# A change to a kernel

A Trainium2 kernel in raw Bass for eight cores. Each change is traced through the code before it is run; then its result is given, and at the end why.

## The inputs

From the reference program:

~~~python
D_MODEL = 1024
BATCH = 16
SEQ = 2048
DEPTH = 1
HEAD_DIM = 64
DIFF_HEADS = 4
DIFF_VDIM = 2 * HEAD_DIM
DIL_HEADS = 8
DIL_CONFIGS = ((128, 1), (512, 4), (2048, 16))
DIFF_WIDTH = DIFF_HEADS * DIFF_VDIM
DIL_WIDTH = DIL_HEADS * HEAD_DIM
MIX_WIDTH = DIFF_WIDTH + DIL_WIDTH
DIFF_QK_COLS = DIFF_HEADS * 2 * HEAD_DIM
IN_COLS = 2 * DIFF_QK_COLS + DIFF_WIDTH + 3 * DIL_WIDTH
D_FF = 2816
ROPE_THETA = 500000.0
ROPE_DIM = HEAD_DIM // 4
BLOCK = 128
EPS = 1e-5
def setup_inputs(seed: int = 0) -> dict:
    key = jax.random.key(seed)
    ks = jax.random.split(key, 20)
    f32 = jnp.float32
    def nrm(k, shape, scale):
        return jax.random.normal(k, shape, f32) * scale
    def gain(k, shape):
        return 1.0 + 0.02 * jax.random.normal(k, shape, f32)
    return {
        "x": jax.random.normal(ks[0], (BATCH, SEQ, D_MODEL), f32),
        "positions": jnp.broadcast_to(jnp.arange(SEQ, dtype=jnp.int32), (BATCH, SEQ)),
        "ffn1_norm": gain(ks[1], (DEPTH, D_MODEL)),
        "ffn1_gate": nrm(ks[2], (DEPTH, D_MODEL, D_FF), D_MODEL ** -0.5),
        "ffn1_up": nrm(ks[3], (DEPTH, D_MODEL, D_FF), D_MODEL ** -0.5),
        "ffn1_down": nrm(ks[4], (DEPTH, D_FF, D_MODEL), D_FF ** -0.5),
        "mix_norm": gain(ks[5], (DEPTH, D_MODEL)),
        "w_in": nrm(ks[6], (DEPTH, D_MODEL, IN_COLS), D_MODEL ** -0.5),
        "lambda_q1": nrm(ks[7], (DEPTH, HEAD_DIM), 0.1),
        "lambda_k1": nrm(ks[8], (DEPTH, HEAD_DIM), 0.1),
        "lambda_q2": nrm(ks[9], (DEPTH, HEAD_DIM), 0.1),
        "lambda_k2": nrm(ks[10], (DEPTH, HEAD_DIM), 0.1),
        "subln_gain": gain(ks[11], (DEPTH, DIFF_VDIM)),
        "w_out": nrm(ks[12], (DEPTH, MIX_WIDTH, D_MODEL), MIX_WIDTH ** -0.5),
        "ffn2_norm": gain(ks[13], (DEPTH, D_MODEL)),
        "ffn2_gate": nrm(ks[14], (DEPTH, D_MODEL, D_FF), D_MODEL ** -0.5),
        "ffn2_up": nrm(ks[15], (DEPTH, D_MODEL, D_FF), D_MODEL ** -0.5),
        "ffn2_down": nrm(ks[16], (DEPTH, D_FF, D_MODEL), D_FF ** -0.5),
        "final_norm": gain(ks[17], (D_MODEL,)),
    }
~~~

## The kernel

This version passes the check below. Parts that the changes do not touch are left out, as marked.

~~~python
import math
from contextlib import ExitStack
import numpy as np
import ml_dtypes
import concourse.bass as bass
import concourse.mybir as mybir
from concourse.bass_utils import run_bass_kernel_spmd
F32 = mybir.dt.float32
BF16 = mybir.dt.bfloat16
I32 = mybir.dt.int32
ALU = mybir.AluOpType
AF = mybir.ActivationFunctionType
# ... lines 13 to 16 left out
S = 2048
# ... lines 18 to 23 left out
GROUP_OF = [g for g, grp in enumerate(GROUPS) for _ in grp]
NHEAD = 3
FFN_ORDER = [(c, tq) for tq in range(4) for c in range(NHEAD)] + [(c, tq) for c in range(NHEAD, NCH) for tq in range(4)]
FFN_POS = {ct: i for i, ct in enumerate(FFN_ORDER)}
# ... lines 28 to 39 left out
NU = 8
PRE = 20
class Step:
    def __init__(self, u, kind, qt, m):
        self.u, self.kind, self.qt, self.m = u, kind, qt, m
        if kind == "A":
            self.jj = max(0, m - 4 * qt)
            self.width = 512 - 128 * self.jj
            self.masked = m >= 4 * qt
        else:
            self.blocks = dil_blocks(kind, qt)
            self.width = 128 * len(self.blocks)
            self.masked = True
        self.last = kind == "A" and m == 4 * qt + 3
def dil_blocks(kind, qt):
    if kind == "d1":
        return [(512 * qt + 128 * j, 512 * qt + 128 * j, 1, 4 * qt + j, j) for j in range(4)]
    if kind == "b1":
        return [(512 * qt + 128 * (j - 1), 512 * qt + 128 * j, 1, 4 * qt + j - 1, j) for j in range(4) if 4 * qt + j > 0]
    if kind == "d4":
        return [(512 * qt + r, 512 * qt + r, 4, 4 * qt + r, r) for r in range(4)]
    if kind == "b4":
        return [(512 * (qt - 1) + r, 512 * qt + r, 4, 4 * (qt - 1) + r, r) for r in range(4)]
    return [(4 * qt + r, 4 * qt + r, 16, 4 * qt + r, 4 * qt + r) for r in range(4)]
STEPS = []
UNIT0 = []
for _u in range(NU):
    UNIT0.append(len(STEPS))
    if _u < 4:
        STEPS += [Step(_u, "A", _t, _m) for _t in range(4) for _m in range(4 * _t + 4)]
    else:
        STEPS += [Step(_u, "d16", _g, 0) for _g in range(4)]
        for _t in range(4):
            STEPS += [Step(_u, _k, _t, 0) for _k in (("d1", "b1", "d4", "b4") if _t else ("d1", "b1", "d4"))]
            STEPS[-1].last = True
UNIT0.append(len(STEPS))
NS = len(STEPS)
LAG = 3
def running(flags):
    out = [0]
    for f in flags:
        out.append(out[-1] + int(f))
    return out
# ... lines 83 to 127 stand in the diff
    def din(name, shape, dt=F32):
        return nc.dram_tensor(name, list(shape), dt, kind="ExternalInput").ap()
    x_in = din("x", [NSEQ, S, D])
    pos_in = din("positions", [NSEQ, S], I32)
    g_ffn1 = din("ffn1_norm", [1, D])
    w1g = din("ffn1_gate", [D, DFF])
    w1u = din("ffn1_up", [D, DFF])
    w1d = din("ffn1_down", [DFF, D])
    g_mix = din("mix_norm", [1, D])
# ... lines 137 to 152 left out
    w_in_v = w_in.rearrange("(dc p) f -> p dc f", p=128)
# ... lines 154 to 158 left out
    hT = sb("hT", [128, 8, S], BF16)
# ... lines 160 to 163 left out
    ident = sb("ident", [128, 128], BF16)
# ... lines 165 to 171 left out
    gcol = sb("gcol", [128, 1], F32)
# ... lines 173 to 190 left out
    V1 = U16[:, 8192:12320].rearrange("p (s b c) -> p s b c", s=2, b=16)
    mixT = U16[:, 12320:28704].rearrange("p (s t) -> p s t", s=8)
    am = U16[:, 28704:30752].bitcast(F32).rearrange("p (k j c) -> p k j c", k=2, j=4)
    rb = U16[:, 28704:30752].bitcast(F32).rearrange("p (k t) -> p k t", k=2)
    an = U16[:, 30752:31776].rearrange("p (k j c) -> p k j c", k=2, j=4)
    QK = U16[:, 33824:42016].rearrange("p (s t) -> p s t", s=4)
    CS = U16[:, 42016:44064].rearrange("p (s t) -> p s t", s=2)
    RR = U16[:, 44064:46112].rearrange("p (s t) -> p s t", s=2)
    win = U16[:, 46112:52256].rearrange("p (s c f) -> p s c f", s=6, c=8)
# ... lines 200 to 208 left out
    pall = es.enter_context(nc.psum_tensor("pall", [128, 8, 512], F32))
    pb = [pall[:, i, :] for i in range(8)]
    pt = [[pb[i].bitcast(BF16) for i in two] for two in ((0, 1), (2, 3), (2, 3))]
    pt7 = pb[7].bitcast(BF16)
# ... lines 213 to 222 left out
    d_win = [sem(f"d_win{i}") for i in range(6)]
# ... lines 224 to 231 left out
    pe_u, pe_s, pe_av, pe_o = sem("pe_u"), sem("pe_s"), sem("pe_av"), sem("pe_o")
# ... lines 233 to 236 left out
    act_pj = sem("act_pj")
    dve_init, dve_hb, dve_hT = sem("dve_init"), sem("dve_hb"), sem("dve_hT")
    dve_aT, dve_y, dve_rt, dve_o, dve_os = sem("dve_aT"), sem("dve_y"), sem("dve_rt"), sem("dve_o"), sem("dve_os")
    dve_one, dve_tt, dve_ro, dve_m = sem("dve_one"), sem("dve_tt"), sem("dve_ro"), sem("dve_m")
    dve_rd, dve_t, dve_q, dve_ss, dve_x = sem("dve_rd"), sem("dve_t"), sem("dve_q"), sem("dve_ss"), sem("dve_x")
    pool_an = sem("pool_an")
    def use_count(s, n):
        return s * NUSE + n + 1
    def item_made(s, u, k):
        return use_count(s, USE_ITEM[12 * u + k])
# ... lines 247 to 253 stand in the diff
    def values_done(s, i):
        return s * VALUES[NS] + VALUES[i + 1]
    def of_parity(s, u):
        return s * 4 + u // 2 + 1
    def dil_of_parity(s, u):
        return s * 2 + (u - 4) // 2 + 1
    GATHERS, SCATTERS = 20, 4
    block = es.enter_context(nc.Block())
    def sp_gain(e, tn):
# ... lines 263 to 269 left out
    def sp_gather(e, s, u, qk):
        par = u % 2
        for hf in range(2):
            ts = slice(hf * 1024, (hf + 1) * 1024)
            r0 = 64 * hf + 32 * qk
            e.dma_start(out=RR[r0:r0 + 32, 0, :], in_=QK[48:80, 2 * par + qk, ts]).then_inc(d_ga[par], 16)
            for k in range(4):
                p0 = 48 + 8 * (k ^ 1)
                e.dma_start(out=RR[r0 + 8 * k:r0 + 8 * k + 8, 1, :],
                            in_=QK[p0:p0 + 8, 2 * par + qk, ts]).then_inc(d_ga[par], 16)
    def sp_unit(e, s, u):
# ... lines 281 to 283 left out
        e.wait_ge(act_pj, item_done(s, u, 3))
        sp_gather(e, s, u, 0)
        e.wait_ge(act_pj, item_done(s, u, 7))
        sp_gather(e, s, u, 1)
        e.wait_ge(dve_ro, 6 * (s * NU + u + 1))
        for hf in range(2):
            for qk in range(2):
                r0 = 64 * hf + 32 * qk
                e.dma_start(out=QK[48:80, 2 * par + qk, hf * 1024:(hf + 1) * 1024],
                            in_=RR[r0:r0 + 32, 0, :]).then_inc(d_sc[par], 16)
        if u >= 4:
            e.wait_ge(act_pj, item_done(s, u, 11))
            e.dma_start(out=v_dram[par].rearrange("(b i) c -> i b c", i=128), in_=V1[:, par, :, 0:128]).then_inc(d_vs[par], 16)
# ... lines 297 to 300 left out
            if u >= 6:
                e.wait_ge(pe_av, values_done(s, UNIT0[u - 1] - 1))
# ... lines 303 to 307 left out
    def _(e):
        sp_x(e, 0, 0)
        e.dma_start(out=ident[:], in_=c_ident).then_inc(d_ident, 16)
# ... lines 311 to 315 left out
        for i, lap in enumerate((lq1, lk1, lq2, lk2)):
            e.dma_start(out=lamt[:, i, :], in_=lap.partition_broadcast(128)).then_inc(d_lam, 16)
        e.dma_start(out=gcol[:], in_=subln.rearrange("o e -> e o")).then_inc(d_lam, 16)
# ... lines 319 to 321 left out
        for s in range(NSEQ):
# ... lines 323 to 332 left out
            for u in range(NU):
                sp_unit(e, s, u)
            e.wait_ge(pe_u, item_made(s, NU - 1, 11))
            sp_gain(e, 3 * s + 2)
            e.wait_ge(dve_ro, 6 * NU * (s + 1))
            e.dma_start(out=gain_f, in_=g_fin.partition_broadcast(128)).then_inc(d_gain_f, 16)
            for b in range(12, 16):
                e.wait_ge(pe_av, values_done(s, UNIT0[7 if b < 14 else 8] - 1))
# ... lines 341 to 354 left out
    def pool_gate_up(e, f, c):
        wg_v, wu_v = (w.rearrange("(dc p) f -> p dc f", p=128) for w in ffn_w[f % 2][0:2])
        cs = slice(c * 128, (c + 1) * 128)
        held = ring_before(f, c, 3)
        if held:
            e.wait_ge(pe_gate, held[0] * NIT + FFN_POS[held[1], 3] + 1)
        e.dma_start(out=wg_r[:, c % 3], in_=wg_v[:, :, cs]).then_inc(d_wg[c % 3], 16)
        if held:
            e.wait_ge(pe_up, held[0] * NIT + FFN_POS[held[1], 3] + 1)
        e.dma_start(out=wu_r[:, c % 3], in_=wu_v[:, :, cs]).then_inc(d_wu[c % 3], 16)
    def pool_down(e, f, c):
        held = ring_before(f, c, 6)
        if held:
            e.wait_ge(pe_down, (held[0] * NG + GROUP_OF[held[1]] + 1) * 32)
        e.dma_start(out=wd_r[:, c % 6], in_=ffn_w[f % 2][2][c * 128:(c + 1) * 128, :]).then_inc(d_wd[c % 6], 16)
    def pool_ffn_head(e, f):
        if f % 2:
            e.wait_ge(pe_av, VALUES[NS] * (f // 2 + 1))
# ... lines 373 to 382 left out
    def pool_win(e, s, u):
        cols = (128 * u, 512 + 128 * u, 1024 + 128 * u) if u < 4 else tuple(1536 + 512 * k + 128 * (u - 4) for k in range(3))
        for k, col in enumerate(cols):
            n = 3 * u + k
            if u >= 2:
                e.wait_ge(pe_u, item_made(s, u - 2, 4 * k + 3))
            e.dma_start(out=win[:, n % 6], in_=w_in_v[:, :, col:col + 128]).then_inc(d_win[n % 6], 16)
    def pool_scale(e, s, t):
        tg, k = 16 * s + t, t % 2
        e.wait_ge(act_r4, tg + 1)
        if t >= 2:
            e.wait_ge(pe_u, use_count(s, USE_TURN[t - 2]))
        e.tensor_tensor(out=an[:, k], in0=am[:, k], in1=rs4[:, k, :].unsqueeze(2).to_broadcast([128, 4, 128]),
                        op=ALU.mult).then_inc(pool_an, 1)
    def pool_mixer(e, s):
        for u in range(NU):
            if u + 2 < NU:
# ... lines 400 to 403 left out
        e.wait_ge(pe_u, item_made(s, NU - 1, 11))
        for j in range(4, 8):
            e.dma_start(out=wout[1][:, j - 4, :], in_=w_out[j * 128:(j + 1) * 128, :]).then_inc(d_wout, 16)
        e.wait_ge(pe_s, s * NS + UNIT0[NU - 1])
# ... lines 408 to 410 left out
    def _(e):
# ... lines 412 to 421 left out
    def pe_turn(e, tn, t):
# ... lines 423 to 428 left out
        else:
            if tn % 3 == 2:
                e.wait_ge(act_e, NS * (tn // 3 + 1))
            elif tn % 3 == 1:
                e.wait_ge(dve_aT, (2 * (tn // 3) + 1) * NIT)
            elif tn > 0:
                e.wait_ge(act_silu, 2 * (tn // 3) * NIT)
        for dc in range(8):
            ins = e.transpose(pt[tn % 3][k][:, dc * 128:(dc + 1) * 128], hb[:, k, dc * 128:(dc + 1) * 128], ident[:])
        ins.then_inc(pe_tr, 1)
# ... lines 439 to 443 left out
    def pe_gate_up(e, f, c, tq):
        it = f * NIT + FFN_POS[c, tq]
        k = it % 2
        ts = slice(tq * 512, (tq + 1) * 512)
# ... lines 448 to 450 left out
        for dc in range(8):
            ins = e.matmul(pb[k], lhsT=wg_r[:, c % 3, dc, :], rhs=hT[:, dc, ts], start=dc == 0, stop=dc == 7)
        ins.then_inc(pe_gate, 1)
# ... lines 454 to 456 left out
        for dc in range(8):
            ins = e.matmul(pb[2 + k], lhsT=wu_r[:, c % 3, dc, :], rhs=hT[:, dc, ts], start=dc == 0, stop=dc == 7)
        ins.then_inc(pe_up, 1)
    def pe_y_block(e, f, g, b):
# ... lines 461 to 466 left out
        for dh in range(2):
# ... lines 468 to 470 left out
            for cc in grp:
                ins = e.matmul(pb[4 + yi % 4], lhsT=aT[:, cc % 8, b * 128:(b + 1) * 128],
                               rhs=wd_r[:, cc % 6, dh * 512:(dh + 1) * 512], start=cc == grp[0], stop=cc == grp[-1])
            ins.then_inc(pe_down, 1)
    def pe_ffn_head(e, f, tn, turned):
        for tq in range(4):
            for t in range(max(turned, 4 * tq), 4 * tq + 4):
                if t == 4 * tq and tq > 0:
                    e.wait_ge(act_silu, f * NIT + FFN_POS[NHEAD - 1, tq - 1] + 1)
                pe_turn(e, tn, t)
            pe_hT_block(e, tn, 4 * tq + 3)
            if turned == NT and tq == 0:
                pe_hT_block(e, tn, NT - 1)
                if f % 2 == 1:
                    e.wait_ge(dve_o, 32 * (f // 2 + 1))
            for c in range(NHEAD):
                pe_gate_up(e, f, c, tq)
    def pe_ffn_body(e, f):
        for c in range(NHEAD, NCH):
            for tq in range(4):
                pe_gate_up(e, f, c, tq)
            g = GROUP_OF[c]
# ... lines 493 to 529 stand in the diff
        g = s * NS + i
        par, kp = st.u % 2, g % 2
        Qt, Kt = QK[:, 2 * par, :], QK[:, 2 * par + 1, :]
        if i == UNIT0[st.u]:
            e.wait_ge(act_pj, item_done(s, st.u, 7))
            e.wait_ge(d_sc[par], 16 * SCATTERS * of_parity(s, st.u))
        if i >= 2:
            e.wait_ge(act_e, g - 1)
        if st.kind == "A":
            q0 = st.qt * 512 + 128 * st.jj
            for c in range(2):
                ps = slice(64 * c, 64 * c + 64)
                ins = e.matmul(pb[2 * kp + c][:, 0:st.width], lhsT=Kt[ps, st.m * 128:(st.m + 1) * 128],
                               rhs=Qt[ps, q0:(st.qt + 1) * 512], start=True, stop=True)
        else:
            for n, (k0, q0, d, v, o) in enumerate(st.blocks):
                for h in range(2):
                    ps = slice(64 * h, 64 * h + 64)
                    ins = e.matmul(pb[2 * kp + h][:, 128 * n:128 * n + 128], lhsT=Kt[ps, k0:k0 + 127 * d + 1:d],
                                   rhs=Qt[ps, q0:q0 + 127 * d + 1:d], start=True, stop=True)
        ins.then_inc(pe_s, 1)
    def pe_values_diff(e, s, i):
        st = STEPS[i]
        par, slot = st.u % 2, (s * NS + i) % 4
        t = 4 * st.u + st.qt
        e.wait_ge(act_e, s * NS + i + 1)
        if i == UNIT0[st.u]:
            e.wait_ge(act_pj, item_done(s, st.u, 11))
        if st.masked:
            e.wait_ge(dve_m, s * MASKS[NS] + MASKS[i + 1])
        for j in range(st.jj, 4):
            for c in range(2):
                n = 2 * j + c
                if st.m == 0 and n % 3 == 0:
                    if t == 0:
                        wait_taken(e, s, PRE - 1)
                    else:
                        e.wait_ge(dve_q, 4 * (16 * s + t - 1) + 2 + n // 3)
                ins = e.matmul(pb[4 + n // 3][:, n % 3 * 129:n % 3 * 129 + 129],
                               lhsT=PT[:, slot, c, (j - st.jj) * 128:(j - st.jj + 1) * 128], rhs=V1[:, par, st.m, :],
                               start=st.m == 0 and n % 3 == 0, stop=False, skip_group_check=True)
        ins.then_inc(pe_av, 1)
    def pe_values_dil(e, s, i):
        st = STEPS[i]
        par, slot = st.u % 2, (s * NS + i) % 4
        t = 4 * (st.u - 4) + st.qt
        X, Y = pb[4 + 2 * (t % 2)], pb[5]
        e.wait_ge(dve_m, s * MASKS[NS] + MASKS[i + 1])
        if st.kind == "d1":
            if t >= 2:
                e.wait_ge(dve_x, 16 * s + t - 1)
            else:
                e.wait_ge(dve_q, 64 * (s + 1))
            if t >= 1:
                e.wait_ge(act_y, 16 * s + t)
            if st.qt == 0:
                e.wait_ge(act_pj, item_done(s, st.u, 11))
                e.wait_ge(d_vl[par], 32 * dil_of_parity(s, st.u))
        V = V1 if st.kind in ("d1", "b1") else V4
        n0 = st.blocks[0][4]
        for n, (k0, q0, d, v, o) in enumerate(st.blocks):
            cols = slice(128 * o, 128 * o + 128) if d == 1 else slice(o, 512, 4)
            for h in range(2):
                hs = slice(64 * h, 64 * h + 64)
                e.matmul(X[hs, cols], lhsT=V[:, par, v, hs], rhs=PT[:, slot, h, 128 * n:128 * n + 128],
                         start=st.kind == "d1" and n == 0, stop=False, skip_group_check=True)
        for h in range(2):
            hs = slice(64 * h, 64 * h + 64)
            if st.kind in ("d1", "b1"):
                out, rhs = Y[hs, 128 * n0:512], PT[:, slot, h, 0:st.width]
            else:
                out, rhs = Y[hs, :].rearrange("p (i r) -> p r i", r=4), PT[:, slot, h, :].rearrange("p (r i) -> p r i", r=4)
            ins = e.matmul(out, lhsT=onesb[:], rhs=rhs, start=st.kind == "d1", stop=False, skip_group_check=True)
        if st.kind == "d1":
            q = slice(32 * st.qt, 32 * st.qt + 32)
            for r in range(16):
                for h in range(2):
                    hs = slice(64 * h, 64 * h + 64)
                    e.matmul(X[hs, r:512:16], lhsT=V16[:, par, r, hs], rhs=PT16[:, h, 128 * r + q.start:128 * r + q.stop],
                             start=False, stop=False, skip_group_check=True)
            for h in range(2):
                hs = slice(64 * h, 64 * h + 64)
                ins = e.matmul(Y[hs, :].rearrange("p (i r) -> p r i", r=16), lhsT=onesb[:],
# ... lines 613 to 634 stand in the diff
            e.wait_ge(dve_tt, 16 * (s + 1))
            wait_taken(e, s, NUSE - 1)
            e.wait_ge(dve_x, 16 * (s + 1))
        for dh in range(2):
            yi = s * 32 + b * 2 + dh
            if b >= 2:
                e.wait_ge(dve_o, yi - 3)
            for j in range(8):
                ins = e.matmul(pb[4 + yi % 4], lhsT=mixT[:, j, b * 128:(b + 1) * 128],
                               rhs=wout[j // 4][:, j % 4, dh * 512:(dh + 1) * 512], start=j == 0, stop=j == 7)
            ins.then_inc(pe_o, 1)
    @block.tensor
    def _(e):
# ... lines 648 to 669 left out
    def act_square(e, tn, t):
        seq, w = divmod(tn, 3)
        i = tn * 16 + t
        src = x_sb[:, t, :]
        if w == 0 and seq == 0:
            e.wait_ge(d_x[t], 16)
        elif w == 0:
            src = xst[:, t % 3, :]
            e.wait_ge(d_xt[t % 3], 16 * ((seq - 1) * len(range(t % 3, NT, 3)) + t // 3 + 1))
        elif w == 1:
# ... lines 680 to 688 left out
        e.activation(out=junk[:], in_=src, func=AF.Square, accum_out=ss[:, 0, t:t + 1]).then_inc(act_sq, 1)
# ... lines 690 to 701 left out
    def act_turn(e, tn, t):
        e.wait_ge(pe_tr, tn * 16 + t + 1)
        e.copy(out=hT[:, :, t * 128:(t + 1) * 128], in_=pt[tn % 3][t % 2].rearrange("p (c t) -> p c t", c=8)).then_inc(act_hT, 1)
# ... lines 705 to 731 left out
    def act_ffn(e, f):
        for c, tq in FFN_ORDER:
            it = f * NIT + FFN_POS[c, tq]
# ... lines 735 to 738 left out
            e.activation(out=sg[:, k, :], in_=pb[k], func=AF.Silu).then_inc(act_silu, 1)
            if f == 0 and c == 0 and tq < 3:
                for t in range(4 * tq + 4, 4 * tq + 8):
                    act_square(e, 0, t)
                act_root(e, 0, 4 * tq + 4, 4)
            if f % 2 == 0 and f > 0 and FFN_POS[c, tq] < 12:
                q, r = divmod(FFN_POS[c, tq], 3)
# ... lines 746 to 750 left out
            if f % 2 == 0 and 6 <= c < 8 and tq == 2:
                act_sin_tile(e, f // 2, c - 6, 0)
            if f % 2 == 0 and 7 <= c < 9 and tq == 0:
                act_sin_tile(e, f // 2, c - 7, 1)
    def act_exp(e, s, i):
        st = STEPS[i]
        g = s * NS + i
        kp = g % 2
        e.wait_ge(pe_s, g + 1)
        if st.kind == "d16":
            out = PT16[:, :, 512 * st.qt:512 * (st.qt + 1)]
            if st.u > 4:
                e.wait_ge(pe_av, values_done(s, UNIT0[st.u] - 4))
        else:
            out = PT[:, g % 4, :, 0:st.width]
            if i >= 4:
                e.wait_ge(pe_av, values_done(s, i - 4))
        e.activation(out=out, in_=pall[:, 2 * kp:2 * kp + 2, 0:st.width], func=AF.Exp, scale=0.125).then_inc(act_e, 1)
    def act_rms(e, s, t):
        tg, k = 16 * s + t, t % 2
        e.wait_ge(dve_ss, 4 * (tg + 1))
        if tg >= 2:
            e.wait_ge(pool_an, tg - 1)
        e.activation(out=rs4[:, k, :], in_=ss4[:, k, :], func=AF.Ln, bias=epsc[:], scale=1.0 / 128).then_inc(act_l4, 1)
        e.wait_ge(act_l4, tg + 1)
        e.activation(out=rs4[:, k, :], in_=rs4[:, k, :], func=AF.Exp, scale=-0.5).then_inc(act_r4, 1)
    def act_den(e, s, i):
        t = 4 * (STEPS[i].u - 4) + STEPS[i].qt
        e.wait_ge(pe_av, values_done(s, i))
        if t >= 2:
            e.wait_ge(dve_x, 16 * s + t - 1)
        else:
            e.wait_ge(pool_an, 16 * (s + 1))
        e.activation(out=rb[:, t % 2, :], in_=pb[5], func=AF.Ln).then_inc(act_y, 1)
    def act_rec(e, s, i):
# ... lines 786 to 815 stand in the diff
        for t in range(4):
            act_stat(e, 0, t)
        e.wait_ge(dve_init, 3)
        e.activation(out=lams[:, 2:4], in_=lams[:, 0:2], func=AF.Exp).then_inc(act_lam, 1)
        for s in range(NSEQ):
            act_ffn(e, 2 * s)
            for b in range(NT + 2):
                if b < NT:
                    act_stat(e, 3 * s + 1, b)
# ... lines 825 to 843 left out
    def dve_norm_block(e, tn, t):
# ... lines 845 to 850 left out
        src = xst[:, t % 3, :] if tn % 3 == 0 and tn > 0 else x_sb[:, t, :]
        e.scalar_tensor_tensor(out=hb[:, k, :], in0=src, scalar=rstd[:, 0, t:t + 1],
                               in1=gain_b if tn % 3 == 2 else gain_a,
                               op0=ALU.mult, op1=ALU.mult).then_inc(dve_hb, 1)
    def dve_turn(e, tn, t):
        e.wait_ge(pe_tr, tn * 16 + t + 1)
        e.tensor_copy(out=hT[:, :, t * 128:(t + 1) * 128],
                      in_=pt[tn % 3][t % 2].rearrange("p (c t) -> p c t", c=8)).then_inc(dve_hT, 1)
    def dve_y_block(e, f, g, b):
        for dh in range(2):
# ... lines 861 to 867 left out
            e.scalar_tensor_tensor(out=xs, in0=pb[4 + yi % 4], scalar=0.5, in1=xs, op0=ALU.mult, op1=ALU.add).then_inc(dve_y, 1)
    def dve_gate(e, f, c, tq):
        it = f * NIT + FFN_POS[c, tq]
# ... lines 871 to 873 left out
        if c >= 8:
            e.wait_ge(pe_down, (f * NG + GROUP_OF[c - 8]) * 32 + 8 * (tq + 1))
        e.tensor_tensor(out=aT[:, c % 8, tq * 512:(tq + 1) * 512], in0=sg[:, k, :], in1=pb[2 + k], op=ALU.mult).then_inc(dve_aT, 1)
    def dve_final(e, s, t):
# ... lines 878 to 882 left out
        e.scalar_tensor_tensor(out=ostage[:, t % 4, :], in0=x_sb[:, t, :], scalar=rstd[:, 1, t:t + 1], in1=gain_f,
                               op0=ALU.mult, op1=ALU.mult).then_inc(dve_os, 1)
    def dve_final_part(e, f, it):
        q, r = divmod(it - 3, 3)
# ... lines 887 to 889 left out
    def dve_ffn_head(e, f, tn, turned):
        for tq in range(4):
            for t in range(max(turned, 4 * tq), 4 * tq + 5):
                if t < min(NT, 4 * tq + 4):
                    dve_norm_block(e, tn, t)
                if t > max(turned, 4 * tq):
                    dve_turn(e, tn, t - 1)
            if f == 0 and tq == 0:
                dve_lambda(e)
            for c in range(NHEAD):
                dve_gate(e, f, c, tq)
                dve_final_part(e, f, FFN_POS[c, tq])
    def dve_ffn_body(e, f):
        for c in range(NHEAD, NCH):
            for tq in range(4):
                dve_gate(e, f, c, tq)
                dve_final_part(e, f, FFN_POS[c, tq])
                if f % 2 == 0 and 6 <= c < 8:
                    dve_table(e, f // 2, c - 6, tq)
# ... lines 909 to 912 left out
    def dve_table(e, s, ch, part):
# ... lines 914 to 916 left out
        if part == 0:
# ... lines 918 to 922 left out
            e.tensor_scalar(out=ang, in0=posi[:, ch * 512:(ch + 1) * 512], scalar1=invf[:, 0:1], scalar2=None,
                            op0=ALU.mult).then_inc(dve_rt, 1)
            e.wait_ge(dve_rt, n + 1)
            e.tensor_scalar(out=ni, in0=ang, scalar1=1.0 / (2 * PI), scalar2=None, op0=ALU.mult).then_inc(dve_rt, 1)
# ... lines 927 to 929 left out
            e.scalar_tensor_tensor(out=r_, in0=ni, scalar=-2 * PI, in1=ang, op0=ALU.mult, op1=ALU.add).then_inc(dve_rt, 1)
        elif part == 1:
            dve_wrap(e, n + 3)
        elif part == 2:
            e.wait_ge(act_sin, 4 * s + 2 * ch + 1)
            e.wait_ge(dve_rt, n + 6)
            e.tensor_scalar(out=r_, in0=r_, scalar1=PI / 2, scalar2=None, op0=ALU.add).then_inc(dve_rt, 1)
        else:
            dve_wrap(e, n + 7)
    def dve_wrap(e, n):
        r_, m_ = rope_r[:, 0, :], rope_r[:, 1, :]
        e.wait_ge(dve_rt, n)
        e.tensor_scalar(out=m_, in0=r_, scalar1=PIC, scalar2=-2 * PI, op0=ALU.is_gt, op1=ALU.mult).then_inc(dve_rt, 1)
        e.wait_ge(dve_rt, n + 1)
# ... lines 944 to 954 stand in the diff
        e.wait_ge(d_ga[par], 16 * GATHERS * of_parity(s, u))
        if u == 0:
            e.wait_ge(act_sin, 4 * (s + 1))
            e.wait_ge(pe_tr, 16 * (3 * s + 2))
        for ch in range(2):
            cs = slice(512 * ch, 512 * ch + 512)
            if n + 3 * ch > 0:
                e.wait_ge(dve_ro, n + 3 * ch)
            e.tensor_tensor(out=rt[:, 0, :], in0=RR[:, 0, cs], in1=CS[:, 0, cs], op=ALU.mult).then_inc(dve_ro, 1)
            e.tensor_tensor(out=rt[:, 1, :], in0=RR[:, 1, cs], in1=CS[:, 1, cs], op=ALU.mult).then_inc(dve_ro, 1)
            e.wait_ge(dve_ro, n + 3 * ch + 2)
            e.tensor_tensor(out=RR[:, 0, cs], in0=rt[:, 0, :], in1=rt[:, 1, :], op=ALU.add).then_inc(dve_ro, 1)
    def dve_mask(e, s, i):
        st = STEPS[i]
        e.wait_ge(act_e, s * NS + i + 1)
        nb = 1 if st.kind == "A" else len(st.blocks)
        if st.kind == "d16":
            v = PT16[:, :, 512 * st.qt:512 * (st.qt + 1)]
        else:
            v = PT[:, (s * NS + i) % 4, :, 0:128 * nb]
        v = v.rearrange("p h (n q) -> p h n q", q=128)
        mk = maskb[:, 128:256] if st.kind in ("b1", "b4") else maskb[:, 0:128]
        e.tensor_tensor(out=v, in0=v, in1=mk.unsqueeze(1).unsqueeze(1).to_broadcast([128, 2, nb, 128]),
                        op=ALU.mult).then_inc(dve_m, 1)
    def dve_blocks(e, s, i):
        st = STEPS[i]
        if st.kind != "A" or st.m <= 4 * st.qt:
            return
        js = ((0,), (1, 2), (3,))[st.m - 4 * st.qt - 1]
        t = 4 * st.u + st.qt
        tg, k = 16 * s + t, t % 2
        n0 = 4 * tg + js[0]
        def sums(n):
            return 2048 + 512 * (n // 3) + 129 * (n % 3)
        e.wait_ge(pe_av, values_done(s, i))
        if js[0] == 0 and tg >= 2:
            e.wait_ge(pool_an, tg - 1)
            e.wait_ge(act_l4, tg - 1)
        if n0 > 0:
            e.wait_ge(dve_ss, n0)
        for j in js:
            d1, d2 = sums(2 * j) + 128, sums(2 * j + 1) + 128
            e.reciprocal(out=rden[:, k, 2 * j:2 * j + 2], in_=pflat[:, d1:d2 + 1:d2 - d1]).then_inc(dve_rd, 1)
        for j in js:
            o2 = sums(2 * j + 1)
            e.wait_ge(dve_rd, 4 * tg + j + 1)
            e.tensor_scalar(out=tmpj[:, j, :], in0=pflat[:, o2:o2 + 128], scalar1=rden[:, k, 2 * j + 1:2 * j + 2],
                            scalar2=neglam[:, 0:1], op0=ALU.mult, op1=ALU.mult).then_inc(dve_t, 1)
        for j in js:
            o1 = sums(2 * j)
            e.wait_ge(dve_t, 4 * tg + j + 1)
            e.scalar_tensor_tensor(out=am[:, k, j, :], in0=pflat[:, o1:o1 + 128], scalar=rden[:, k, 2 * j:2 * j + 1],
                                   in1=tmpj[:, j, :], op0=ALU.mult, op1=ALU.add).then_inc(dve_q, 1)
        for j in js:
            e.wait_ge(dve_q, 4 * tg + j + 1)
            e.scalar_tensor_tensor(out=tmpj[:, j, :], in0=am[:, k, j, :], scalar=1.0, in1=am[:, k, j, :], op0=ALU.mult,
                                   op1=ALU.mult, accum_out=ss4[:, k, j:j + 1]).then_inc(dve_ss, 1)
    def dve_div(e, s, i):
        st = STEPS[i]
        t = 4 * (st.u - 4) + st.qt
        e.wait_ge(act_r, 16 * s + t + 1)
        e.tensor_tensor(out=mixT[:, st.u, st.qt * 512:(st.qt + 1) * 512], in0=pb[4 + 2 * (t % 2)], in1=rb[:, t % 2, :],
                        op=ALU.mult).then_inc(dve_x, 1)
    def dve_mixer(e, s):
# ... lines 1019 to 1035 stand in the diff
            xs = x_sb[:, b, dh * 512:(dh + 1) * 512]
            e.wait_ge(pe_o, yi + 1)
            if b >= 12:
                e.wait_ge(d_xr[b - 12], 16 * (s + 1))
            e.tensor_tensor(out=xs, in0=pb[4 + yi % 4], in1=xs, op=ALU.add).then_inc(dve_o, 1)
    def dve_lambda(e):
        e.wait_ge(d_lam, 80)
        e.tensor_tensor(out=lamt[:, 0, :], in0=lamt[:, 0, :], in1=lamt[:, 1, :], op=ALU.mult)
        e.tensor_tensor(out=lamt[:, 2, :], in0=lamt[:, 2, :], in1=lamt[:, 3, :], op=ALU.mult)
        e.tensor_scalar(out=gcol[:], in0=gcol[:], scalar1=1.0 - LAMBDA_INIT, scalar2=None, op0=ALU.mult).then_inc(dve_init, 1)
# ... lines 1046 to 1054 left out
    def _(e):
        e.memset(onesb[:], 1.0)
        e.memset(epsc[:], EPS).then_inc(dve_init, 1)
        for s in range(NSEQ):
# ... lines 1059 to 1073 left out
            for b in range(NT):
# ... lines 1075 to 1077 left out
                elif b >= 1:
# ... lines 1079 to 1099 left out
def make_in_maps(inputs):
    consts = make_consts()
    w = {}
    for k, v in inputs.items():
# ... lines 1104 to 1110 left out
        if k == "w_in":
            for c0 in (0, 512, 1536, 2048):
                t = a[:, c0:c0 + 512].reshape(D, 4, 128)
                a = np.concatenate([a[:, :c0], np.concatenate([t[:, :, 16:64], t[:, :, 0:16], t[:, :, 64:]], axis=2).reshape(D, 512),
                                    a[:, c0 + 512:]], axis=1)
# ... lines 1116 to 1119 left out
    for c in range(NCORES):
# ... lines 1121 to 1124 left out
        maps.append(m)
# ... lines 1126 to 1131 left out
~~~

## The check

Each version is built for the chip and then run in the instruction-level simulator with its race detector on. The run must end, and the outputs must be finite and agree with the reference within bounds. A version can fail by a data race, a semaphore race, a deadlock, NaN or inf, wrong values, a read of memory that it has not written, or a refusal by the build. The simulator fills memory that was never written with NaN and refuses most reads of bytes that still belong to an earlier tile.

## Change 1, to the kernel above

~~~diff
--- before.py
+++ after.py
@@ -83,45 +83,59 @@
 MASKS = running(st.masked for st in STEPS)
 VALUES = running(st.kind != "d16" for st in STEPS)
 TILE_OF = running(st.last for st in STEPS)
-def fill_plan():
-    fill = [None] * NS
-    for u in range(NU - 1):
-        b, v0 = UNIT0[u], 12 * (u + 1)
-        if u == 0:
-            plan = zip((3, 7, 15, 27), range(8, 12))
-        elif u < 4:
-            plan = zip((1, 3, 7, 9, 12, 15, 18, 21, 24, 27, 31, 35), range(12))
-        else:
-            plan = zip((0, 1, 2, 3, 4, 5, 6, 7, 9, 10, 11, 12), range(12))
-        for t, k in plan:
-            fill[b + t] = v0 + k
-    return fill
-FILL = fill_plan()
-TURN = [None] * NS
-USE_ITEM, USE_TURN, USES = {}, {}, []
+ROUNDS = [(_i, _i + 1) for _i in range(0, UNIT0[4], 2)] + [(_i,) for _i in range(UNIT0[4], NS)]
+NR = len(ROUNDS)
+DIL0 = UNIT0[4] // 2
+PRODUCTS = [ROUNDS[_r - 1] if 0 < _r < DIL0 else () for _r in range(NR)]
+PRODUCTS[DIL0], PRODUCTS[DIL0 + 1] = (UNIT0[4] - 2,), (UNIT0[4] - 1,)
+for _r in range(DIL0 + LAG, NR):
+    PRODUCTS[_r] = (ROUNDS[_r][0] - LAG,)
+class Use:
+    def __init__(self, kind, which, part=None):
+        self.kind, self.which, self.part = kind, which, part
+        self.width = 512 if part is None else 256
+        self.n = None
+USES = [Use("p", _k) for _k in range(PRE)]
+FILL = [[] for _ in range(NR)]
+RMS = [None] * NR
 def use_plan():
-    for k in range(PRE):
-        USE_ITEM[k] = len(USES)
-        USES.append("p")
     due = []
-    for i in range(NS):
-        if FILL[i] is not None:
-            USE_ITEM[FILL[i]] = len(USES)
-            USES.append("p")
-        elif due and i >= due[0][0]:
-            TURN[i] = due.pop(0)[1]
-            USE_TURN[TURN[i]] = len(USES)
-            USES.append("t")
-        if STEPS[i].kind == "A" and STEPS[i].last:
-            due.append((i + 10, 4 * STEPS[i].u + STEPS[i].qt))
+    for r, steps in enumerate(ROUNDS):
+        u = STEPS[steps[0]].u
+        if u < 4:
+            local = r - UNIT0[u] // 2
+            counts = [0, 1, 1, 1, 0, 1, 0, 0, 1, 0, 0, 1, 0, 1, 0, 1] if u == 0 else [2, 2, 2, 2, 0, 2, 0, 1, 1, 2, 0, 2, 1, 1, 1, 1, 0, 2, 2]
+            counts += [0] * (20 - len(counts))
+            h = (16 if u == 0 else 0) + sum(counts[:local])
+            if counts[local] == 1:
+                FILL[r].append(Use("p", 12 * (u + 1) + h // 2, h % 2))
+            elif counts[local] == 2:
+                FILL[r].append(Use("p", 12 * (u + 1) + h // 2))
+        elif u < NU - 1:
+            local = steps[0] - UNIT0[u]
+            order = (0, 1, 2, 3, 4, 5, 6, 7, 9, 10, 11, 12)
+            if local in order:
+                FILL[r].append(Use("p", 12 * (u + 1) + order.index(local)))
+        if due and r >= due[0][0] and not FILL[r]:
+            FILL[r].append(Use("t", due.pop(0)[1]))
+        st = STEPS[steps[-1]]
+        if st.kind == "A" and st.last:
+            tile = 4 * st.u + st.qt
+            due.append((r + (5 if r + 1 < DIL0 else 9), tile))
+            RMS[r + (3 if r + 1 < DIL0 else 5)] = tile
+        USES.extend(FILL[r])
     assert not due
 use_plan()
 NUSE = len(USES)
-ITEMS = running(w == "p" for w in USES)
-TURNS = running(w == "t" for w in USES)
-ROPE_AT = {UNIT0[0] + 20: 1}
+for _n, _w in enumerate(USES):
+    _w.n = _n
+ITEMS = running(_w.kind == "p" for _w in USES)
+TURNS = running(_w.kind == "t" for _w in USES)
+USE_ITEM = {_w.which: _w.n for _w in USES if _w.kind == "p"}
+USE_TURN = {_w.which: _w.n for _w in USES if _w.kind == "t"}
+ROPE_AT = {14: 1}
 for _u in range(1, NU - 1):
-    ROPE_AT[UNIT0[_u] + (32 if _u < 4 else 13)] = _u + 1
+    ROPE_AT[UNIT0[_u] // 2 + 16 if _u < 4 else DIL0 + UNIT0[_u] - UNIT0[4] + 12] = _u + 1
 def build_nc():
     nc = bass.Bass("TRN2", target_bir_lowering=False)
     es = ExitStack()
@@ -247,7 +261,7 @@
     def item_done(s, u, k):
         return s * ITEMS[NUSE] + ITEMS[USE_ITEM[12 * u + k] + 1]
     def wait_taken(e, s, n):
-        if USES[n] == "p":
+        if USES[n].kind == "p":
             e.wait_ge(act_pj, s * ITEMS[NUSE] + ITEMS[n + 1])
         else:
             e.wait_ge(dve_tt, s * TURNS[NUSE] + TURNS[n + 1])
@@ -493,37 +507,34 @@
             if c == GROUPS[g][-1] and g < NG - 1:
                 for b in range(NT):
                     pe_y_block(e, f, g, b)
-    def pe_item(e, s, item):
-        u, k = divmod(item, 12)
+    def pe_item(e, s, w):
+        u, k = divmod(w.which, 12)
         kind, idx = divmod(k, 4)
-        use = USE_ITEM[item]
-        w = (3 * u + kind) % 6
-        bank = pb[4 + item % 4] if item < PRE else pb[7]
-        if item == 0:
+        n = (3 * u + kind) % 6
+        bank = pb[4 + w.n % 4] if w.n < PRE else pb[7]
+        if w.n == 0:
             e.wait_ge(dve_y, (2 * s + 1) * NG * 32)
-        if item >= PRE:
-            wait_taken(e, s, use - 1)
-        elif item >= 4:
-            wait_taken(e, s, use - 4)
-        if idx == 0:
-            e.wait_ge(d_win[w], 16 * (s * 4 + (3 * u + kind) // 6 + 1))
+        if w.n >= 4:
+            wait_taken(e, s, w.n - (4 if w.n < PRE else 1))
+        if idx == 0 and not w.part:
+            e.wait_ge(d_win[n], 16 * (s * 4 + (3 * u + kind) // 6 + 1))
         if u == 0 and kind == 0:
             pe_hT_block(e, 3 * s + 1, 4 * idx + 3)
+        t0 = 512 * idx + 256 * (w.part or 0)
         if kind < 2:
             for dc in range(8):
-                ins = e.matmul(bank, lhsT=win[:, w, dc, :], rhs=hT[:, dc, idx * 512:(idx + 1) * 512], start=dc == 0, stop=dc == 7)
-        else:
-            for b in range(4):
-                t0 = idx * 512 + b * 128
+                ins = e.matmul(bank[:, 0:w.width], lhsT=win[:, n, dc, :], rhs=hT[:, dc, t0:t0 + w.width], start=dc == 0, stop=dc == 7)
+        else:
+            for b in range(w.width // 128):
                 for dc in range(8):
-                    ins = e.matmul(bank[:, b * 128:(b + 1) * 128], lhsT=hT[:, dc, t0:t0 + 128], rhs=win[:, w, dc, :],
+                    ins = e.matmul(bank[:, 128 * b:128 * b + 128], lhsT=hT[:, dc, t0 + 128 * b:t0 + 128 * b + 128], rhs=win[:, n, dc, :],
                                    start=dc == 0, stop=dc == 7)
         ins.then_inc(pe_u, 1)
-    def pe_turn_tile(e, s, t):
-        wait_taken(e, s, USE_TURN[t] - 1)
-        e.wait_ge(pool_an, 16 * s + t + 1)
+    def pe_turn_tile(e, s, w):
+        wait_taken(e, s, w.n - 1)
+        e.wait_ge(pool_an, 16 * s + w.which + 1)
         for j in range(4):
-            ins = e.transpose(pt7[:, j * 128:(j + 1) * 128], an[:, t % 2, j, :], ident[:])
+            ins = e.transpose(pt7[:, 128 * j:128 * j + 128], an[:, w.which % 2, j, :], ident[:])
         ins.then_inc(pe_u, 1)
     def pe_scores(e, s, i):
         st = STEPS[i]
@@ -613,22 +624,26 @@
                                rhs=PT16[:, h, :].rearrange("p (r i) -> p r i", r=16)[:, :, q],
                                start=False, stop=False, skip_group_check=True)
         ins.then_inc(pe_av, 1)
+    def pe_values(e, s, i):
+        if STEPS[i].kind == "A":
+            pe_values_diff(e, s, i)
+        elif STEPS[i].kind != "d16":
+            pe_values_dil(e, s, i)
     def pe_mixer(e, s):
-        for item in range(PRE):
-            pe_item(e, s, item)
-        for i in range(NS + LAG):
-            if i < NS:
+        for w in USES[:PRE]:
+            pe_item(e, s, w)
+        for r in range(NR):
+            for i in ROUNDS[r]:
                 pe_scores(e, s, i)
-                if FILL[i] is not None:
-                    pe_item(e, s, FILL[i])
-                if TURN[i] is not None:
-                    pe_turn_tile(e, s, TURN[i])
-            if i >= LAG:
-                kind = STEPS[i - LAG].kind
-                if kind == "A":
-                    pe_values_diff(e, s, i - LAG)
-                elif kind != "d16":
-                    pe_values_dil(e, s, i - LAG)
+            for w in FILL[r]:
+                if w.kind == "p":
+                    pe_item(e, s, w)
+                else:
+                    pe_turn_tile(e, s, w)
+            for i in PRODUCTS[r]:
+                pe_values(e, s, i)
+        for i in range(NS - LAG, NS):
+            pe_values(e, s, i)
     def pe_out_block(e, s, b):
         if b == 0:
             e.wait_ge(d_wout, 128 * (s + 1))
@@ -786,30 +801,39 @@
         t = 4 * (STEPS[i].u - 4) + STEPS[i].qt
         e.wait_ge(act_y, 16 * s + t + 1)
         e.activation(out=rb[:, t % 2, :], in_=rb[:, t % 2, :], func=AF.Exp, scale=-1.0).then_inc(act_r, 1)
-    def act_item(e, s, n):
-        u, k = divmod(n, 12)
+    def act_item(e, s, w):
+        u, k = divmod(w.which, 12)
         kind, idx = divmod(k, 4)
-        bank = pb[4 + n % 4] if n < PRE else pb[7]
-        e.wait_ge(pe_u, item_made(s, u, k))
+        bank = pb[4 + w.n % 4] if w.n < PRE else pb[7]
+        src = bank[:, 0:w.width]
+        t0 = 512 * idx + 256 * (w.part or 0)
+        e.wait_ge(pe_u, use_count(s, w.n))
         if kind < 2:
-            e.copy(out=QK[:, 2 * (u % 2) + kind, idx * 512:(idx + 1) * 512], in_=bank).then_inc(act_pj, 1)
-        else:
-            e.copy(out=V1[:, u % 2, 4 * idx:4 * idx + 4, 0:128], in_=bank.rearrange("p (b c) -> p b c", b=4)).then_inc(act_pj, 1)
+            e.copy(out=QK[:, 2 * (u % 2) + kind, t0:t0 + w.width], in_=src).then_inc(act_pj, 1)
+        else:
+            e.copy(out=V1[:, u % 2, t0 // 128:(t0 + w.width) // 128, 0:128],
+                   in_=src.rearrange("p (b c) -> p b c", c=128)).then_inc(act_pj, 1)
     def act_mixer(e, s):
-        for item in range(PRE):
-            act_item(e, s, item)
-        for i in range(NS + LAG + 1):
-            ends = i >= LAG + 1 and STEPS[i - LAG - 1].kind != "A" and STEPS[i - LAG - 1].last
+        for w in USES[:PRE]:
+            act_item(e, s, w)
+        for r in range(NR):
+            i = ROUNDS[r][0] - LAG - 1
+            ends = i >= UNIT0[4] and STEPS[i].last
             if ends:
-                act_den(e, s, i - LAG - 1)
-            if i < NS:
-                act_exp(e, s, i)
+                act_den(e, s, i)
+            for k in ROUNDS[r]:
+                act_exp(e, s, k)
             if ends:
-                act_rec(e, s, i - LAG - 1)
-            if i < NS and FILL[i] is not None:
-                act_item(e, s, FILL[i])
-            if i >= 6 and STEPS[i - 6].kind == "A" and STEPS[i - 6].last:
-                act_rms(e, s, 4 * STEPS[i - 6].u + STEPS[i - 6].qt)
+                act_rec(e, s, i)
+            for w in FILL[r]:
+                if w.kind == "p":
+                    act_item(e, s, w)
+            if RMS[r] is not None:
+                act_rms(e, s, RMS[r])
+        for i in range(NS - LAG - 1, NS):
+            if STEPS[i].last:
+                act_den(e, s, i)
+                act_rec(e, s, i)
     @block.scalar
     def _(e):
         e.wait_ge(dve_init, 1)
@@ -944,11 +968,11 @@
         e.tensor_tensor(out=r_, in0=r_, in1=m_, op=ALU.add).then_inc(dve_rt, 1)
         e.wait_ge(dve_rt, n + 2)
         e.tensor_scalar(out=r_, in0=r_, scalar1=-PIC, scalar2=PIC, op0=ALU.max, op1=ALU.min).then_inc(dve_rt, 1)
-    def dve_turned(e, s, t):
-        h, tq = divmod(t, 4)
-        e.wait_ge(pe_u, use_count(s, USE_TURN[t]))
-        e.tensor_scalar(out=mixT[:, h, tq * 512:(tq + 1) * 512], in0=pt7[:, 0:512], scalar1=gcol[:, 0:1], scalar2=None,
-                        op0=ALU.mult).then_inc(dve_tt, 1)
+    def dve_turned(e, s, w):
+        h, tq = divmod(w.which, 4)
+        e.wait_ge(pe_u, use_count(s, w.n))
+        e.tensor_scalar(out=mixT[:, h, tq * 512:(tq + 1) * 512], in0=pt7[:, 0:512],
+                        scalar1=gcol[:, 0:1], scalar2=None, op0=ALU.mult).then_inc(dve_tt, 1)
     def dve_rope(e, s, u):
         n = 6 * (s * NU + u)
         par = u % 2
@@ -1019,17 +1043,26 @@
         e.memset(V1[:, :, :, 128:129], 1.0).then_inc(dve_one, 1)
         e.wait_ge(dve_one, s + 1)
         dve_rope(e, s, 0)
-        for i in range(NS + LAG + 2):
-            if 1 <= i <= NS and TURN[i - 1] is not None:
-                dve_turned(e, s, TURN[i - 1])
-            if LAG + 1 <= i < NS + LAG + 1:
-                dve_blocks(e, s, i - LAG - 1)
-            if i >= LAG + 2 and STEPS[i - LAG - 2].kind != "A" and STEPS[i - LAG - 2].last:
-                dve_div(e, s, i - LAG - 2)
-            if 1 <= i <= NS and STEPS[i - 1].masked:
-                dve_mask(e, s, i - 1)
-            if i in ROPE_AT:
-                dve_rope(e, s, ROPE_AT[i])
+        for r in range(NR):
+            if r < DIL0:
+                for i in ROUNDS[r]:
+                    if STEPS[i].masked:
+                        dve_mask(e, s, i)
+            for w in FILL[r]:
+                if w.kind == "t":
+                    dve_turned(e, s, w)
+            for i in PRODUCTS[r]:
+                dve_blocks(e, s, i)
+            if r >= DIL0:
+                i = ROUNDS[r][0]
+                if i - LAG - 1 >= UNIT0[4] and STEPS[i - LAG - 1].last:
+                    dve_div(e, s, i - LAG - 1)
+                dve_mask(e, s, i)
+            if r in ROPE_AT:
+                dve_rope(e, s, ROPE_AT[r])
+        for i in range(NS - LAG - 1, NS):
+            if STEPS[i].last:
+                dve_div(e, s, i)
     def dve_out_block(e, s, b):
         for dh in range(2):
             yi = s * 32 + b * 2 + dh
~~~

### Trace

1. Hunks in order.
 - Planner: `ROUNDS`, `PRODUCTS`, `Use`, `FILL`, `RMS`, `use_plan`, `ITEMS`, `TURNS`, `USE_ITEM`, `USE_TURN` and `ROPE_AT` are rebuilt by round.
 - `wait_taken`: reads `.kind`; semaphores `act_pj`, `dve_tt`.
 - `pe_item`, `pe_turn_tile`: half-width items; banks 4-7, `pe_u`, `d_win`.
 - `pe_values`, `pe_mixer`: two scores, then fills, then the last round's products.
 - `act_item`, `act_mixer`: `QK`, `V1` slices by `t0`; order of exps, items, rms, den/rec.
 - `dve_turned`, `dve_mixer`: masks moved first for r < DIL0; tails added.

2. Sizes. Each "A" unit has 4+8+12+16 = 40 steps, so `UNIT0[4]` = 160. Each dilated unit has 4+3+4·3 = 19, so `NS` = 236. `ROUNDS` has 80 pairs and 76 singles, so `NR` = 156 and `DIL0` = 80. `PRODUCTS[1]` = (0,1), `PRODUCTS[79]` = (156,157), then (158,), (159,), () at 82, and step 160 at r = 83. r = 155 gives 232, and the PE tail covers 233..235. Each step is taken once, in order, so `VALUES` counts hold.

3. Does the half-item list cover every item? Unit 0's `counts` sum to 8 with h from 16: items 12+8..12+11 = 20..23, parts 0 and 1. The other list sums 2,4,6,8,8,10,10,11,12,14,14,16,17,18,19,20,20,22,24: twelve items. Each count of 2 starts at an even h (12 at local 9, 14 at 11, 20 at 17), so no item is split wrongly. Units 4-6 use twelve locals. `USE_ITEM` is a dict whose later entry wins, so a split item maps to its second half.

4. Do the counters follow? `pe_u` rises once per Use and `use_count` uses `NUSE`; `act_pj` rises once per "p" Use and `ITEMS` counts halves. `item_done(s,1,11)` therefore means both halves of item 23. `pool_win` waits on `item_made` of the last part, so `win` is not overwritten between halves. `if idx == 0 and not w.part` skips `d_win` only for part 1, which follows part 0 on the same queue.

5. Shapes. Part 1 of idx 2: `t0` = 1280, width 256. `V1[..., 10:12, 0:128]` is [128,2,128], and `src.rearrange("p (b c) -> p b c", c=128)` of 256 columns matches. The QK copy takes 256 columns on both sides. Bank: `w.n` 19 is pb[7]; `w.n` 20 waits `wait_taken(19)` before reusing pb[7]. Later users wait for n-1, whether item or turn.

6. Turn placement. Tiles of unit 0 end at rounds 1, 5, 11, 19; due 6, 10, 16, 24. Rounds 6, 10 and 16 have count 0; 24 is local 4 of unit 1, also 0. The next, 21 and 25, land at 26 and 30 (locals 6 and 10, zeros), and 31 at 36 (local 16). Tile 15 ends at r = 79, due 88: local 8 of unit 4, which is missing from `order`. `RMS` falls at 4, 8, 14, 22, 24, ..., 74, 84, with no slot used twice. Since `not FILL[r]` holds at each, the assertion passes.

7. Can pairs deadlock ACT and PE? `act_exp` of step 2r+1 waits for values of 2r-3, in product round r-1, already ahead of the scores of round r on PE. Those scores wait `act_e >= g - 1`, i.e. exp of step g-2. Trip r = 2: exp 4 waits values 0, PE issued in round 1. A middle trip, r = 40: exp 80 waits values 76 from round 39. At r = 84, exp 164 waits `VALUES[161]`, which ends at step 159. The waits point backwards.

8. Do masks before blocks stall DVE? A round-r mask needs exps of round r, which need products r-1. Those with `st.m == 0` wait `dve_q` of the previous tile, whose last block sits in DVE round r-2, because tiles start at even steps and no pair straddles one. Their own masks are of round r-2. This closes.

9. PSUM among blocks and products: for m = 4qt+1, block 0 reads bank 4 while PE's next step writes n = 4..7, banks 5 and 6. For m = 4qt+2, blocks 1,2 read banks 4,5 while the last step writes n = 6,7, bank 6. The Trainium skill says access by two engines to one bank and quadrant must be guarded; a new tile's start in banks 4, 5, 6 waits `dve_q` +2, +3, +4. Those cover the readers.

10. `am`, `rs4`, `an` reuse. Tile 5's block 0 (DVE round 25) waits `pool_an` for tile 3, whose rms is ACT round 22 and whose scale waits turn 1 (round 10). Tile 2's block 0 (round 11) waits tile 0, rms round 4. Turn 15 at round 88 follows rms 84. `rb` shares bytes with `am`: `act_den` for t < 2 waits `pool_an` 16(s+1), first at r = 90 (step 166 + 4). Pool's `pool_win` calls in the loop wait only on items of unit u, made before unit u's rounds; the rest of `pool_mixer` there is left out.

11. Could items overwrite live `QK` or `V1`? Unit u+1 reuses unit u-1's half. The first QK item is at local 0, after all scores of u-1 on PE; the Trainium skill states that matmuls complete in program order, so `pe_u` covers them. V items start at local 12 (or 9 when dilated), after u-1's products end at local 0 (or 2).

12. Rope. Rope 1 at 14 needs items 12..19, all in `PRE`. Rope 2 at 36 needs Q and K, done by local 11 (round 31). Rope 5 is at local 12 of unit 4, K done at local 7. Scores at the next unit start wait `d_sc`, after rope in DVE order. SP's unit order, with a wait for `item_done(u,11)`, runs ahead of the next unit's gathers.

13. Dilated rounds. `act_den` at round r takes step i-4, whose product is in round r-1. PE's d1 product at i1+3 waits `act_y`, which ACT supplies in round i1+3 before its exp. ACT and DVE tails cover 232..235; 231 is handled at r = 155. `dve_x` and `act_r` reach 16 per sequence. `PT16` of unit 5 waits its prior d1, step `UNIT0[u] - 4`, one round earlier.

14. Weighing: no fault found. The riskiest new access is the half item in pb[7], where a split could release `win` or V1 too early; `USE_ITEM` holding the last part and `wait_taken(e, s, w.n - 1)` close it. Left-out lines use names that still exist as far as printed calls show. A pass is forecast.

Verdict before the run: it passes the check (chance of passing: 88 in 100).

### Result

The version passed the check. It also gave the right result on a Trainium2 chip.

## Why change 1 passed

A near version failed with a data race:

~~~text
PsumBankConflict: PSUM bank conflict (core 0): PE WRITE(pall) and the earlier Activation READ(pall) both use PSUM bank 7, partitions 0-31, and nothing orders them: the earlier instruction is Activation instruction #219 and engine PE is only synchronized with Activation instructions through #218.
Prior Instruction I-25793 : ACT TensorCopy out=[dt.bfloat16@U16_set+10514:[[52256, 128], [129, 2], [1, 128]]] in=[dt.float32@pall_set+3840:[[4096, 128], [1, 256]]]  update:S[act_pj]++1
[cut]
~~~

From that version to this one (the hunks that bear on the fault; 3 others are left out):

~~~diff
--- before.py
+++ after.py
@@ -101,18 +101,15 @@
 def use_plan():
     due = []
-    side = 0
     for r, steps in enumerate(ROUNDS):
         u = STEPS[steps[0]].u
         if u < 4:
             local = r - UNIT0[u] // 2
-            if u == 0:
-                count = 1 if local in (1, 4, 5, 7, 9, 11, 13, 15) else 0
-                first = 16 + [1, 4, 5, 7, 9, 11, 13, 15].index(local) if count else 0
-            else:
-                counts = (2, 2, 1, 1, 2, 2, 1, 1, 1, 1, 2, 2, 1, 1, 1, 1, 1, 1, 0, 0)
-                count, first = counts[local], sum(counts[:local])
-            for h in range(first, first + count):
-                FILL[r].append(Use("p", 12 * (u + 1) + h // 2, h % 2, side))
-                side = 1 - side
+            counts = [0, 1, 1, 1, 0, 1, 0, 0, 1, 0, 0, 1, 0, 1, 0, 1] if u == 0 else [2, 2, 2, 2, 0, 2, 0, 1, 1, 2, 0, 2, 1, 1, 1, 1, 0, 2, 2]
+            counts += [0] * (20 - len(counts))
+            h = (16 if u == 0 else 0) + sum(counts[:local])
+            if counts[local] == 1:
+                FILL[r].append(Use("p", 12 * (u + 1) + h // 2, h % 2))
+            elif counts[local] == 2:
+                FILL[r].append(Use("p", 12 * (u + 1) + h // 2))
         elif u < NU - 1:
             local = steps[0] - UNIT0[u]
@@ -138,15 +134,4 @@
 USE_ITEM = {_w.which: _w.n for _w in USES if _w.kind == "p"}
 USE_TURN = {_w.which: _w.n for _w in USES if _w.kind == "t"}
-def holders():
-    out = []
-    last = {}
-    for w in USES:
-        bank = 4 + w.n % 4 if w.n < PRE else 7
-        sides = (0, 1) if w.width == 512 else (w.side,)
-        out.append(sorted({last[bank, k] for k in sides if (bank, k) in last}))
-        for k in sides:
-            last[bank, k] = w.n
-    return out
-HELD = holders()
 ROPE_AT = {14: 1}
 for _u in range(1, NU - 1):
@@ -530,6 +515,6 @@
         if w.n == 0:
             e.wait_ge(dve_y, (2 * s + 1) * NG * 32)
-        for held in HELD[w.n]:
-            wait_taken(e, s, held)
+        if w.n >= 4:
+            wait_taken(e, s, w.n - (4 if w.n < PRE else 1))
         if idx == 0 and not w.part:
             e.wait_ge(d_win[n], 16 * (s * 4 + (3 * u + kind) // 6 + 1))
@@ -538,21 +523,17 @@
         t0 = 512 * idx + 256 * (w.part or 0)
         if kind < 2:
-            out = bank[:, 256 * w.side:256 * w.side + w.width]
             for dc in range(8):
-                ins = e.matmul(out, lhsT=win[:, n, dc, :], rhs=hT[:, dc, t0:t0 + w.width], start=dc == 0, stop=dc == 7)
+                ins = e.matmul(bank[:, 0:w.width], lhsT=win[:, n, dc, :], rhs=hT[:, dc, t0:t0 + w.width], start=dc == 0, stop=dc == 7)
         else:
             for b in range(w.width // 128):
-                c0 = 256 * w.side + 128 * b
                 for dc in range(8):
-                    ins = e.matmul(bank[:, c0:c0 + 128], lhsT=hT[:, dc, t0 + 128 * b:t0 + 128 * b + 128], rhs=win[:, n, dc, :],
+                    ins = e.matmul(bank[:, 128 * b:128 * b + 128], lhsT=hT[:, dc, t0 + 128 * b:t0 + 128 * b + 128], rhs=win[:, n, dc, :],
                                    start=dc == 0, stop=dc == 7)
         ins.then_inc(pe_u, 1)
     def pe_turn_tile(e, s, w):
-        for held in HELD[w.n]:
-            wait_taken(e, s, held)
+        wait_taken(e, s, w.n - 1)
         e.wait_ge(pool_an, 16 * s + w.which + 1)
         for j in range(4):
-            c0 = 512 * w.side + 128 * j
-            ins = e.transpose(pt7[:, c0:c0 + 128], an[:, w.which % 2, j, :], ident[:])
+            ins = e.transpose(pt7[:, 128 * j:128 * j + 128], an[:, w.which % 2, j, :], ident[:])
         ins.then_inc(pe_u, 1)
     def pe_scores(e, s, i):
@@ -825,5 +806,5 @@
         kind, idx = divmod(k, 4)
         bank = pb[4 + w.n % 4] if w.n < PRE else pb[7]
-        src = bank[:, 256 * w.side:256 * w.side + w.width]
+        src = bank[:, 0:w.width]
         t0 = 512 * idx + 256 * (w.part or 0)
         e.wait_ge(pe_u, use_count(s, w.n))
~~~

The change splits projection items into 256-column halves that share `pb[7]` with full items and turns. That is where it could most easily have broken. The line that keeps it right is `wait_taken(e, s, w.n - (4 if w.n < PRE else 1))`, together with `wait_taken(e, s, w.n - 1)` in `pe_turn_tile`. PE may write `pb[7]` only after the copy of the use just before it, whichever columns that use held.

The near version waited for `HELD[w.n]`, which for a half use is only the last holder of the same `w.side`. Its message names an ACT copy of 256 columns from `pall_set+3840`, which is 7·512 + 256, so side 1 of bank 7. Its output offset 10514 is 8192 + 18·129, so `V1` parity 1, blocks 2 and 3: part 1 of an odd unit's first V item, likely item 20 of unit 1. The PE writer is not identified. Likely it is item 21 part 0 on side 0, which waited for item 20 part 0 (side 0) and not for that copy.

The message goes by bank and partitions, not by columns, and the Trainium skill's PSUM page gives the rule: two engines in one bank and quadrant collide even at disjoint columns, with wrong data on a chip. The version before the change had the same guard as `wait_taken(e, s, use - 1)`.

The trace in hindsight. The forecast was right. Steps 4 and 5 decided it, above all "Later users wait for n-1, whether item or turn", which is the order that the near version lacked.

Step 11 is false for unit 0: "V items start at local 12 (or 9 when dilated)". Unit 0 starts with h = 16, so its V items begin at local 1 and it has no Q or K item. In the first sequence no earlier unit holds that half of `V1`.

The recounts of steps 2, 3, 6, 7, 9, 10 and 13 hold. Step 10 on `pool_mixer` rests partly on left-out lines, and step 14 on unseen callers; the run settles both. Step 14 points to the half item in `pb[7]` and cites the right guard, but it names an early release of `win` or `V1` as the risk, while the near version broke on the PSUM bank itself.

To carry over. When a change lets two half-bank uses share one PSUM bank, check that each PE write waits for the last read of the whole bank by another engine, not only of its own columns.
